# A change to a kernel

A Trainium2 kernel in raw Bass. Each change is traced through the code before it is run; then its result is given, and at the end why.

## The inputs

From the reference program:

~~~python
D_MODEL = 1024
BATCH = 1
SEQ = 512
DEPTH = 1
CHUNK = 64
D_RNN = 1024
RNN_BLOCKS = 16
RNN_BLOCK_DIM = D_RNN // RNN_BLOCKS
CONV_WIDTH = 4
LRU_C = 8.0
N_HEADS = 16
N_KV_HEADS = 4
HEAD_DIM = 64
D_ATTN = N_HEADS * HEAD_DIM
D_KV = N_KV_HEADS * HEAD_DIM
IDX_HEADS = 8
IDX_DIM = 64
TOPK_MAX = 256
D_FF = 4 * D_MODEL
N_BRANCHES = 2
EPS = 1e-6
SPLITS = (D_RNN, D_RNN, D_ATTN, D_KV, D_KV, IDX_HEADS * IDX_DIM, IDX_DIM, IDX_HEADS, N_BRANCHES * D_MODEL)
D_IN = D_RNN + D_RNN + D_ATTN + D_KV + D_KV + IDX_HEADS * IDX_DIM + IDX_DIM + IDX_HEADS + N_BRANCHES * D_MODEL
MEM_LEN = 256
GLA_HEADS = 4
GLA_DK = 64
GLA_DV = 128
GLA_RANK = 16
GLA_TAU = 16.0
GLA_CHUNK = 64
SWA_HEADS = 8
SWA_KV_HEADS = 2
SWA_DH = 64
WINDOW = 128
REL_BUCKETS = 32
REL_MAX_DIST = 128
CROSS_HEADS = 4
CROSS_DH = D_MODEL // CROSS_HEADS
D_FF_2 = 2816
CONV_WIDTH_2 = 3
GLA_KW = GLA_HEADS * GLA_DK
GLA_VW = GLA_HEADS * GLA_DV
SWA_QW = SWA_HEADS * SWA_DH
SWA_KVW = SWA_KV_HEADS * SWA_DH
def setup_inputs(seed=0):
    out = dict(first_inputs(seed))
    for name, value in second_inputs(seed + 1).items():
        if name != "x":
            out[name + "_2"] = value
    return out
def setup_inputs(seed=0):
    import zlib
    import numpy as np
    out = dict(_drawn_inputs(seed))
    spreads = {}
    factors = {'norm1_w': 3.591,
     'rg_ba': 8.0,
     'rg_bx': 8.0,
     'q_norm_w': 8.0,
     'k_norm_w': 8.0,
     'idx_k_norm_w': 6.307,
     'gate_b': 8.0,
     'norm2_w': 2.814,
     'norm_mix_2': 4.761,
     'b_alpha_2': 3.636,
     'gla_gain_2': 8.0,
     'sinks_2': 45.048,
     'norm_cross_2': 8.0,
     'norm_mem_2': 8.0,
     'norm_ffn_2': 15.76,
     'conv_b_2': 32.405,
     'norm_final_2': 8.076}
    for name, (base, spread) in spreads.items():
        noise = np.random.default_rng([zlib.crc32(name.encode()), seed]).standard_normal(out[name].shape)
        drawn = base * np.exp(spread * noise) if base else spread * noise
        out[name] = __import__('jax').numpy.asarray(drawn.astype(out[name].dtype))
    for name, factor in factors.items():
        out[name] = (out[name] * factor).astype(out[name].dtype)
    return out
~~~

## The kernel

This version passes the check below. Parts that the changes do not touch are left out, as marked.

~~~python
from contextlib import ExitStack
import numpy as np
import concourse.bass as bass
from concourse import mybir
F32 = mybir.dt.float32
F32R = mybir.dt.float32r
BF16 = mybir.dt.bfloat16
I32 = mybir.dt.int32
ALU = mybir.AluOpType
ACT = mybir.ActivationFunctionType
AX = mybir.AxisListType.X
ds = bass.ds
P = 128
T = 512
D = 1024
KT = D // P
QT = T // P
MEM = 256
EPS = 1e-6
SLOTS = 4
PIECES = 4
# ... lines 22 to 33 left out
J_OUT2 = 156
# ... lines 35 to 63 left out
    def did(self, ins):
        ins.then_inc(self.sem, 1)
        self.n += 1
# ... lines 67 to 76 left out
def build(nc, w_all, x_t, mem_t, vecs, consts, rg_w, consts2, row_table, out):
    with ExitStack() as ctx:
        def sb(name, shape, dt=F32):
            return ctx.enter_context(nc.sbuf_tensor(name, shape, dt))
        def sem(name):
            return ctx.enter_context(nc.semaphore(name))
        raw = sb("w_raw", [P, SLOTS, KT * P])
        w_hi = sb("w_hi", [P, SLOTS, KT * P], F32R)
        w_lo = sb("w_lo", [P, SLOTS, KT * P], F32R)
        a_hi = sb("a_hi", [P, KT, T], F32R)
        a_lo = sb("a_lo", [P, KT, T], F32R)
        b_hi = sb("b_hi", [P, KT, T], F32R)
        b_lo = sb("b_lo", [P, KT, T], F32R)
        vec = sb("vec", [P, NVEC])
        cst = sb("cst", [P, 4 * P + 8])
        ident = cst[:, 0:P]
# ... lines 93 to 101 left out
        sq = sb("sq", [P, 2, T])
# ... lines 103 to 105 left out
        arena = sb("arena", [P, 38, T])
        x = arena[:, 30:38, :]
        def tiles(i, n=1):
            return arena[:, i:i + n, :]
        def flat(ap):
            return ap.rearrange("p a b -> p (a b)")
# ... lines 112 to 134 left out
        ra = [arena[:, 17, :], arena[:, 18, :]]
        rt = [arena[:, 8, :], arena[:, 19, :]]
        rgw = flat(tiles(24, 4)).rearrange("p (f c) -> p f c", c=2 * P)
        in2 = tiles(0, 19)
        in2_tile = [12] + list(range(12)) + list(range(13, 19))
        c2 = flat(tiles(27, 2))
        w_alpha = c2[:, 0:256]
        rel_rows = c2[:, 256:384]
        bucket = c2[:, 384:768]
        g_qd = tiles(19, 2)
        g_ki = tiles(23, 2)
        g_ke = tiles(25, 2).rearrange("p a b -> p (a b)").rearrange("p (t c) -> p t c", c=256)
        g_bc = tiles(27, 2)
        g_e = arena[:, 29, :]
        g_vt = [arena[:, i, :].rearrange("p (t c) -> p t c", c=P) for i in (27, 28, 29, 0)]
# ... lines 150 to 160 stand in the diff
        c_k = flat(tiles(8, 4)).rearrange("p (k c) -> p k c", c=MEM)
        c_v = flat(tiles(12, 4)).rearrange("p (e c) -> p e c", c=D)
        c_p = [flat(tiles(i, 2)).rearrange("p (n c) -> p n c", c=MEM) for i in (22, 24)]
        c_pt = [[arena[:, i, :] for i in pair] for pair in ((20, 21), (26, 27), (0, 1), (2, 3))]
        c_vt = flat(tiles(16, 4)).rearrange("p (k c) -> p k c", c=MEM)
        memx = flat(tiles(20, 4)).rearrange("p (k c) -> p k c", c=MEM)
        rstd_m = arena[:, 28, 0:MEM]
        f_u = [flat(tiles(i, 2))[:, 0:PAD + T] for i in (0, 2)]
        f_c = [arena[:, 4, :], arena[:, 5, :]]
        f_s = arena[:, 6, :]
        f_h = arena[:, 7, :]
        o_out = tiles(8, 8)
        job_ps = [ctx.enter_context(nc.psum_tensor(f"job{i}", [P, T], F32)) for i in range(2)]
        s_ps = [ctx.enter_context(nc.psum_tensor(f"score{i}", [P, T], F32)) for i in range(3)]
        t_ps = [ctx.enter_context(nc.psum_tensor(f"turn{i}", [P, T], F32)) for i in range(2)]
        o_ps = ctx.enter_context(nc.psum_tensor("o", [P, T], F32))
# ... lines 177 to 182 left out
        def bank(k):
# ... lines 184 to 186 left out
        raw_landed = [sem(f"raw_landed{i}") for i in range(SLOTS)]
        x_landed = [sem(f"x_landed{i}") for i in range(4)]
        SEMS = {}
        def s(name):
            if name not in SEMS:
                SEMS[name] = sem(name)
            return SEMS[name]
        def vcol(name, i=0, n=1):
            if isinstance(i, int):
                return vec[:, VEC[name] + i:VEC[name] + i + n]
            return vec[:, ds(i + VEC[name], n)]
# ... lines 198 to 201 left out
        def _(sp):
            for sl in range(SLOTS):
                if sl >= 1:
                    sp.wait_ge(x_landed[sl], 16)
                sp.dma_start(raw[:, sl], w_all[sl]).then_inc(raw_landed[sl], 16)
            with sp.Fori(1, J_END // SLOTS) as i:
                for sl in range(SLOTS):
                    sp.wait_ge(s("lo_ready"), i * (SLOTS * PIECES) + (sl + 1 - SLOTS) * PIECES)
                    sp.dma_start(raw[:, sl], w_all[ds(i * SLOTS + sl, 1)].rearrange("a p c -> p (a c)")).then_inc(
# ... lines 211 to 216 left out
        def _(pool):
            with pool.Fori(0, J_END // SLOTS) as i:
                for sl in range(SLOTS):
                    pool.wait_ge(s("hi_ready"), i * SLOTS + (sl + 1))
                    for piece in range(PIECES):
                        c = slice(piece * KT * P // PIECES, (piece + 1) * KT * P // PIECES)
                        nc.gpsimd.tensor_tensor(w_lo[:, sl, c], raw[:, sl, c], w_hi[:, sl, c].bitcast(F32),
                                                ALU.subtract).then_inc(s("lo_ready"), 1)
# ... lines 225 to 232 left out
        w_max = [small[:, 32 + 4 * i:36 + 4 * i] for i in range(2)]
        w_sum = [small[:, 40 + 4 * i:44 + 4 * i] for i in range(2)]
        w_snk = [small[:, 48 + 4 * i:52 + 4 * i] for i in range(2)]
        w_inv = [small[:, 56 + 4 * i:60 + 4 * i] for i in range(2)]
        neg_sinks = small[:, 64:72]
        @block.tensor
        def _(pe):
            mm, tp = nc.tensor.matmul, nc.tensor.transpose
            def block_of(k, kts, hi, lo, n=T, last=7, pieces=False):
                sl, ps = k % SLOTS, bank(k)
                for kt in kts:
                    if pieces and kt % (KT // PIECES) == 0:
                        pe.wait_ge(s("lo_ready"), k * PIECES + kt * PIECES // KT + 1)
# ... lines 246 to 252 left out
            def open_job(k, m=0):
                if not early(k, m):
                    pe.wait_ge(s("lo_ready"), m * (4 * PIECES) + (k + 1) * PIECES)
                if not (isinstance(m, int) and k + 4 * m < 5):
                    pe.wait_ge(s("job_taken"), 4 * m + (k - 1) if k > 6 else 2)
            def job(k, hi, lo, m=0, n=T, last=7, tiles_ready=None):
                open_job(k, m)
                if tiles_ready is None:
                    block_of(k, range(last + 1), hi, lo, n, last, early(k, m)).then_inc(s("job_done"), 1)
                    return
                counts, base = tiles_ready
                for kt in range(last + 1):
                    pe.wait_ge(counts, base + kt + 1)
                    ins = block_of(k, [kt], hi, lo, n, last, early(k, m))
                ins.then_inc(s("job_done"), 1)
# ... lines 268 to 274 left out
            def spread(ps, col, tokens=QT, rows=slice(0, P)):
                for t in range(tokens):
                    ins = mm(ps[rows, t * P:t * P + P],
                             rcol[:, t, col:col + 1].to_broadcast([P, rows.stop - rows.start]),
                             ident, start=True, stop=True)
# ... lines 280 to 427 left out
            with pe.Fori(1, 4) as g:
# ... lines 429 to 431 left out
                with pe.Fori(0, 2) as i:
                    for c in range(4):
                        job(J_FF + 8 + c, a_hi, a_lo, m=g * 4 + i,
                            tiles_ready=(s("flo_ready"), g * 8) if c == 0 else None)
# ... lines 436 to 443 left out
            pe.wait_ge(s("job_taken"), J_IN2 + 1)
            mm(s_ps[2][:, 0:384], rel_rows, bucket, start=True, stop=True).then_inc(s("rel_mm"), 1)
# ... lines 446 to 449 left out
            pe.wait_ge(s("job_taken"), J_IN2 + 9)
# ... lines 451 to 497 left out
            def go_spread(h):
                pe.wait_ge(s("go_inv"), h + 1)
                if h >= 2:
                    pe.wait_ge(s("go_normed"), h - 1)
                spread(job_ps[h % 2], 4 + h).then_inc(s("go_spread"), 1)
            for c2 in range(2):
                pe.wait_ge(s("at_ready"), 2 * c2 + 2)
                if c2 == 1:
# ... lines 506 to 508 left out
                    pe.wait_ge(s("go_ready"), 2)
                    pe.wait_ge(s("go_sq"), 2)
                for half in range(2):
                    h = 2 * c2 + half
                    for t in range(QT):
                        c = slice(t * P, t * P + P)
                        mm((o_ps, s_ps[1])[half][:, c], g_vt[h][:, t, :], g_at[h][:, c], start=t == 0, stop=False,
                           skip_group_check=True)
                for n in range(1, 8):
                    for half in range(2):
                        r = slice(64 * half, 64 * half + 64)
                        c = slice(64 * n, 64 * n + 64)
                        ins = mm((o_ps, s_ps[1])[half][:, c], g_st[r, c2, n, :], g_qd[r, c2, c],
                                 start=False, stop=n == 7, skip_group_check=True)
                        if n == 7:
                            ins.then_inc(s("go_mm"), 1)
            in2_jobs(18, 1)
            go_square_sum(2)
            go_square_sum(3)
            pe.wait_ge(s("job_taken"), J_OUT2)
            go_spread(0)
            go_spread(1)
            for t in range(QT):
                ins = tp(t_ps[0][:, t * P:t * P + P], in2[:, 18, t * P:t * P + P], ident)
            ins.then_inc(s("sv_turned"), 1)
            def bias_band(c):
                mm(t_ps[(c + 1) % 2][:], flip, s_toep[:, 2 * c:2 * c + 2, :], start=True, stop=True).then_inc(
# ... lines 536 to 541 stand in the diff
            for c in (2, 3):
# ... lines 543 to 593 stand in the diff
            for c in range(2, 8):
                job(J_QC + c, b_hi, b_lo)
            job(J_MEM, a_hi, a_lo, n=MEM, tiles_ready=(s("memlo_ready"), 0))
            pe.wait_ge(s("memacc_done"), 8)
            sum_stat(acc, 20, ones2, 2).then_inc(s("norm_sum"), 1)
            norm_job(5, J_MEM + 1, a_hi, a_lo, MEM, 2)
            def cross_scores(c):
                pe.wait_ge(s("job_taken"), J_MEM + 2 * c + 2)
                if c >= 2:
                    pe.wait_ge(s("cr_exp"), 4 * (c - 1))
                for q in range(QT):
                    for e in range(2):
                        ins = mm(banks[c % 2][q // 2][:, q % 2 * 256:q % 2 * 256 + 256],
# ... lines 607 to 609 left out
            def turn_values(c):
                pe.wait_ge(s("job_taken"), J_MEM + 8 + 2 * c + 2)
# ... lines 612 to 628 left out
            def cross_values(c):
                pe.wait_ge(s("cv_ready"), c + 1)
                for k in range(2):
                    if c >= 1:
                        pe.wait_ge(s("clo_ready"), 2 * c + k - 1)
                    else:
                        pe.wait_ge(s("job_taken"), J_OC - 1 + k)
# ... lines 636 to 672 left out
            k, done = J_FF2, 0
            for gi, g in enumerate(FF2_GROUPS):
# ... lines 675 to 683 left out
                k, done = k + 2 * g, done + g
                open_job(k)
                for kt in range(g - 2):
                    pe.wait_ge(s("hlo_ready"), done - g + kt + 1)
# ... lines 688 to 690 left out
                for kt in (g - 2, g - 1):
                    pe.wait_ge(s("hlo_ready"), done - g + kt + 1)
                    ins = block_of(k, [kt], a_hi, a_lo, last=g - 1)
                ins.then_inc(s("job_done"), 1)
                block_of(k + 1, range(g - 2, g), a_hi, a_lo, last=g - 1).then_inc(s("job_done"), 1)
# ... lines 696 to 708 left out
        def _(act):
            fn = nc.scalar.activation
            def split(k, m=0):
                sl = k % SLOTS
                act.wait_ge(raw_landed[sl], 16 * m + 16 * (k // SLOTS + 1))
                if not (isinstance(m, int) and k + 4 * m < SLOTS):
                    act.wait_ge(s("job_done"), 4 * m + (k - 3))
                fn(w_hi[:, sl], raw[:, sl], ACT.Copy).then_inc(s("hi_ready"), 1)
# ... lines 717 to 727 left out
            def prep(n, f, name, hi):
                square_tile(n, f, x[:, f, :])
                fn(hi[:, f, :], x[:, f, :], ACT.Copy, scale=vcol(name, f)).then_inc(s("xhi_ready"), 1)
# ... lines 731 to 764 left out
            fn(iw, t_ps[1][:].rearrange("p (t c) -> p t c", c=P)[:, :, 64:72], ACT.Copy,
               scale=float((64 ** -0.5) * (8 ** -0.5))).then_inc(s("iw_ready"), 1)
# ... lines 767 to 797 left out
            def conv_head(f):
# ... lines 799 to 802 left out
                fn(rc[u], rx[u][:, PAD:PAD + T], ACT.Identity, scale=vcol("conv_w", f + 24),
                   bias=vcol("conv_b", f)).then_inc(s("conv_head"), 1)
# ... lines 805 to 869 left out
            for p in range(8):
# ... lines 871 to 881 left out
                fn(gate, gate, ACT.Tanh, scale=0.5, bias=scol(48, p)).then_inc(s("gate_ready"), 1)
                take_turned(p)
                act.wait_ge(s("att_pv"), p + 1)
                fn(y_att[:, p, :], o_ps[:], ACT.Copy).then_inc(s("att_out"), 1)
# ... lines 886 to 888 left out
            with act.Fori(0, 2) as i:
                for c in range(4):
                    split(J_G1 + 3 + c, i)
                    fn(at(b_hi, i * 4 + c), at(y_att, i * 4 + c), ACT.Copy).then_inc(s("yhi_ready"), 1)
                    act.wait_ge(s("job_taken"), i * 4 + (J_G1 + c + 1))
                    fn(at(sg1, i * 4 + c), at(sg1, i * 4 + c), ACT.Tanh, scale=0.5,
                       bias=scol(56, i * 4 + c)).then_inc(s("sg_ready"), 1)
            with act.Fori(0, 2) as i:
                for c in range(4):
                    split(J_OA + 3 + c, i)
                    act.wait_ge(s("mix_ready"), i * 4 + (c + 1))
                    fn(at(a_hi, i * 4 + c), at(mix, i * 4 + c), ACT.Copy, scale=0.5).then_inc(s("mhi_ready"), 1)
            for f in range(8):
                split(J_OUT + 3 + f)
                act.wait_ge(s("job_taken"), J_OUT + f + 1)
                prep(1, f, "norm2", b_hi)
            def ff_hidden(c, g, i):
                n = g * 8 + i * 4 + (c + 1)
                act.wait_ge(s("job_taken"), g * 16 + i * 4 + (J_FF + c + 1))
# ... lines 908 to 933 left out
            for f in range(8):
                split(J_FF + 59 + f)
                act.wait_ge(s("job_taken"), J_FF + 57 + f)
# ... lines 937 to 944 left out
            fn(row_sb[:, 0:384], s_ps[2][:, 0:384], ACT.Copy).then_inc(s("rel_row"), 1)
# ... lines 946 to 948 left out
            for c in range(2):
                act.wait_ge(s("z_min"), c + 1)
                fn(sq[:, c, :], s_ps[c][:], ACT.Abs, bias=vcol("b_alpha", c)).then_inc(s("gla_ln"), 1)
            act.wait_ge(s("gla_ln"), 2)
            for c in range(2):
                fn(sq[:, c, :], sq[:, c, :], ACT.Exp, scale=-1.0).then_inc(s("gla_ln"), 1)
            act.wait_ge(s("gla_ln"), 4)
            for c in range(2):
                fn(sq[:, c, :], sq[:, c, :], ACT.Ln, bias=1.0).then_inc(s("gla_ln"), 1)
            split(J_IN2 + 8)
            act.wait_ge(s("row_stored"), 16)
            for c in range(2):
# ... lines 961 to 963 left out
                else:
                    act.wait_ge(s("g_end_ready"), 1)
                    fn(g_dec, g_end, ACT.Exp, scale=1 / 16).then_inc(s("gla_dec"), 1)
                fn(g_e, g_bc[:, c, :], ACT.Exp, scale=1 / 16).then_inc(s("gla_exp"), 1)
                fn(sq[:, 0, :], g_bc[:, c, :], ACT.Exp, scale=-1 / 16).then_inc(s("gla_exp"), 1)
                act.wait_ge(s("gla_left"), c + 1)
                fn(sq[:, 1, :], sq[:, 1, :], ACT.Exp, scale=1 / 16).then_inc(s("gla_exp"), 1)
# ... lines 971 to 974 left out
            for h in range(4):
                if h == 2:
                    split(J_IN2 + 14)
                act.wait_ge(s("gv_turned"), h + 1)
                fn(g_vt[h], t_ps[h % 2][:].rearrange("p (t c) -> p t c", c=P), ACT.Copy).then_inc(
                    s("gvt_ready"), 1)
            split(J_IN2 + 15)
            for c in range(2):
                act.wait_ge(s("gk_turned"), c + 1)
                fn(g_ke[:, :, c * P:c * P + P], t_ps[c][:].rearrange("p (t c) -> p t c", c=P),
                   ACT.Copy).then_inc(s("get_ready"), 1)
            for k in range(16, 20):
                split(J_IN2 + k)
                if k == 17:
                    act.wait_ge(s("job_taken"), J_IN2 + 13)
# ... lines 990 to 997 stand in the diff
            def go_square_root(h):
                act.wait_ge(s("go_sum"), h + 1)
                fn(rcol[:, :, 4 + h], go_sums[h][:, :, 0], ACT.Sqrt, scale=1.0 / P, bias=eps).then_inc(s("go_root"), 1)
            go_take(0)
            go_take(1)
            go_square_root(0)
            split(J_IN2 + 20)
            go_square_root(1)
            go_take(2)
            go_take(3)
            split(J_IN2 + 21)
            act.dma_start(s_toep, bass.AP(row_table.tensor, 0, [[1, P], [384, 8], [1, 256]])).then_inc(
                s("toep_landed"), 16)
            go_square_root(2)
            go_square_root(3)
            def bias_copy(c):
                act.wait_ge(s("bias_mm"), c + 1)
                fn(s_bias[:, 2 * c:2 * c + 2, :], t_ps[(c + 1) % 2][:].rearrange("p (h c) -> p h c", c=256),
# ... lines 1016 to 1060 stand in the diff
            norm_root(4)
            split(J_QC + 4)
            take_rstd(4)
            act.wait_ge(s("mem_landed"), 16)
            act.wait_ge(s("acc_done"), 32)
            for f in range(8):
                if f < 6:
                    split(J_QC + 5 + f)
                if f >= 2:
                    act.wait_ge(s("memacc_done"), f - 1)
                fn(sq[:, f % 2, 0:MEM], memx[:, f, :], ACT.Square).then_inc(s("memsq"), 1)
                fn(a_hi[:, f, 0:MEM], memx[:, f, :], ACT.Copy, scale=vcol("mem", f)).then_inc(s("memhi"), 1)
            split(J_MEM + 3)
# ... lines 1074 to 1079 left out
            def cross_exp(c):
                act.wait_ge(s("cr_max"), c + 1)
                for q in range(QT):
                    fn(c_p[c % 2][:, q, :], bank2[c % 2][q // 2][:, q % 2 * 256:q % 2 * 256 + 256], ACT.Exp,
                       bias=w_max[c % 2][:, q:q + 1], scale=1 / 16,
# ... lines 1085 to 1090 left out
            def take_turned(c):
                for e in range(2):
                    act.wait_ge(s("cr_turn"), 2 * c + e + 1)
                    fn(c_pt[c][e], t_ps[e][:], ACT.Copy).then_inc(s("cr_pt"), 1)
            def take_values(c):
                act.wait_ge(s("cv_turned"), c + 1)
                fn(c_v[:, :, 2 * c * P:(2 * c + 2) * P], t_ps[0][:].rearrange("p (e c) -> p e c", c=2 * P),
                   ACT.Copy).then_inc(s("cv_ready"), 1)
            def high_values(c):
                for k in range(2):
                    act.wait_ge(s("cr_pv"), 2 * c + k + 1)
                    fn(a_hi[:, 2 * c + k, :], job_ps[k][:], ACT.Copy).then_inc(s("chi_ready"), 1)
# ... lines 1103 to 1133 left out
            for f in range(8):
                split(J_OC + 3 + f)
                act.wait_ge(s("job_taken"), J_OC + f + 1)
                prep(4, f, "ffn", b_hi)
            def ff2_pair(p, job0, i, f, m):
                for u in range(2):
                    act.wait_ge(s("job_taken"), i * 4 + (job0 + u + 1))
                    col = i * 2 + (22 * u + p)
                    fn(f_c[u], f_u[u][:, PAD:PAD + T], ACT.Identity, scale=vcol("conv_w2", col + 88),
                       bias=vcol("conv_b2", col)).then_inc(s("f_head"), 1)
# ... lines 1144 to 1146 left out
                fn(at(a_hi, i * 2 + f), f_h, ACT.Copy).then_inc(s("hhi_ready"), 1)
            k, done = J_FF2, 0
            for gi, g in enumerate(FF2_GROUPS):
# ... lines 1150 to 1163 left out
                k, done = k + 2 * g, done + g
# ... lines 1165 to 1181 left out
        def _(dve):
            v = nc.vector
            st = Steps(dve, s("dve_step"))
            did, settle = st.did, st.wait
            def stt(out_, a, sc, b, op0=ALU.mult, op1=ALU.mult):
                return v.scalar_tensor_tensor(out=out_, in0=a, scalar=sc, in1=b, op0=op0, op1=op1)
            def tt(out_, a, b, op):
                return v.tensor_tensor(out_, a, b, op)
            def ts(out_, a, s1, s2=None, op0=ALU.mult, op1=ALU.bypass):
                if s2 is None:
                    return v.tensor_scalar(out_, a, s1, None, op0)
                return v.tensor_scalar(out_, a, s1, s2, op0, op1)
            def done(k, m=0):
                dve.wait_ge(s("job_done"), 4 * m + (k + 1))
# ... lines 1196 to 1209 left out
            def prep(n, f, name, hi, lo):
                add_square(n, f)
                lo_part(n, f, name, hi, lo)
# ... lines 1213 to 1423 left out
            def add_to_x(k, f):
                done(k)
                tt(x[:, f, :], x[:, f, :], job_ps[k % 2][:], ALU.add).then_inc(s("job_taken"), 1)
                dve.wait_ge(s("job_taken"), k + 1)
# ... lines 1428 to 1431 left out
            def ff_hidden(c, g, i):
# ... lines 1433 to 1437 left out
                stt(act_t[:, c % 2, :], job_ps[k % 2][:], 0.0, rstd[:], ALU.max, ALU.mult).then_inc(
# ... lines 1439 to 1442 left out
            def ff_down(c, g, i):
                done(J_FF + 8 + c, g * 4 + i)
                xf = at(x, i * 4 + c)
                tt(xf, xf, job_ps[(J_FF + c) % 2][:], ALU.add).then_inc(s("job_taken"), 1)
# ... lines 1447 to 1466 left out
            def take_in2(first, n=1):
                for k in range(first, first + n):
                    take(J_IN2 + k, in2[:, in2_tile[k], :])
# ... lines 1470 to 1472 left out
            for c in range(2):
                ts(g_bc[:, c, :], s_ps[c][:], vcol("b_alpha", c), 0.0, ALU.add, ALU.min).then_inc(
# ... lines 1475 to 1496 left out
            for c in range(2):
# ... lines 1498 to 1500 left out
                tt(sq[:, 1, :].rearrange("p (n c) -> p n c", c=64),
                   g_end[:, c, :].unsqueeze(2).to_broadcast([P, 8, 64]), bc8, ALU.subtract).then_inc(
# ... lines 1503 to 1505 left out
                tt(g_ki[:, c, :], in2[:, 2 + c, :], sq[:, 0, :], ALU.mult).then_inc(s("g_ki_ready"), 1)
# ... lines 1507 to 1509 left out
                tt(in2[:, 2 + c, :], in2[:, 2 + c, :], sq[:, 1, :], ALU.mult).then_inc(s("gk_end"), 1)
# ... lines 1511 to 1515 left out
            for h in range(4):
# ... lines 1517 to 1519 left out
                v.copy_predicated(g_at[h].rearrange("p (t c) -> p t c", c=P),
                                  in_chunk.bitcast(I32).unsqueeze(1).to_broadcast([P, QT, P]),
                                  (s_ps + s_ps)[h][:].rearrange("p (t c) -> p t c", c=P)).then_inc(
                    s("at_ready"), 1)
            dve.wait_ge(s("gla_dec"), 1)
            for n in range(7):
                dve.wait_ge(s("state_mm"), n // 2 + 1)
                if n >= 1:
                    dve.wait_ge(s("state_taken"), n)
                    settle()
                if n in (2, 4, 6):
                    take_in2(12 + n // 2)
                for h in range(4):
                    r = slice(64 * (h % 2), 64 * (h % 2) + 64)
                    new, add = g_st[r, h // 2, n + 1, :], t_ps[n % 2][r, h * P:h * P + P]
                    if n == 0:
                        ins = v.tensor_copy(new, add)
                    else:
                        ins = stt(new, g_st[r, h // 2, n, :], g_dec[r, h // 2, n:n + 1], add, ALU.mult, ALU.add)
# ... lines 1539 to 1613 stand in the diff
                dve.wait_ge(s("memsq"), f + 1)
                if f == 0:
                    v.tensor_copy(acc[:, 0:MEM], sq[:, 0, 0:MEM]).then_inc(s("memacc_done"), 1)
                else:
                    dve.wait_ge(s("memacc_done"), f)
                    tt(acc[:, 0:MEM], acc[:, 0:MEM], sq[:, f % 2, 0:MEM], ALU.add).then_inc(s("memacc_done"), 1)
                dve.wait_ge(s("memhi"), f + 1)
                stt(a_lo[:, f, 0:MEM], memx[:, f, :], vcol("mem", f), a_hi[:, f, 0:MEM].bitcast(F32), ALU.mult,
                    ALU.subtract).then_inc(s("memlo_ready"), 1)
            norm_inverse(5, 2)
            def cross_max(c):
                dve.wait_ge(s("cr_mm"), c + 1)
                for b in range(2):
                    did(v.tensor_reduce(w_max[c % 2][:, 2 * b:2 * b + 2],
                                        banks[c % 2][b][:].rearrange("p (q c) -> p q c", c=MEM), AX, ALU.max))
                settle()
                ts(w_max[c % 2], w_max[c % 2], -1.0 / 16).then_inc(s("cr_max"), 1)
            def cross_inverse(c):
                dve.wait_ge(s("cr_exp"), 4 * c + 4)
                v.reciprocal(w_inv[c % 2], w_sum[c % 2]).then_inc(s("cr_inv"), 1)
# ... lines 1634 to 1667 left out
            def ff2_pair(p, job0, i, f, m):
                for u in range(2):
                    take(job0 + u, f_u[u][:, PAD:PAD + T], m=i)
                    dve.wait_ge(s("job_taken"), i * 4 + (job0 + u + 1))
                    for j in range(2):
                        dve.wait_ge(s("f_head"), i * 4 + (2 * m + u + 1)) if j == 0 else settle()
# ... lines 1674 to 1680 left out
                tt(f_h, f_s, f_c[1], ALU.mult).then_inc(s("f_prod"), 1)
                dve.wait_ge(s("hhi_ready"), i * 2 + (m + 1))
                dve.wait_ge(s("f_prod"), i * 2 + (m + 1))
                tt(at(a_lo, i * 2 + f), f_h, at(a_hi, i * 2 + f).bitcast(F32), ALU.subtract).then_inc(
                    s("hlo_ready"), 1)
            k, before = J_FF2, 0
            for gi, g in enumerate(FF2_GROUPS):
# ... lines 1688 to 1690 left out
                first = 1 if gi == 0 else 0
# ... lines 1692 to 1697 left out
                if gi < len(FF2_GROUPS) - 1:
                    with dve.Fori(0, 2) as i:
                        for c in range(4):
                            done(k + c, i)
                            xf = at(x, i * 4 + c)
                            tt(xf, xf, job_ps[(k + c) % 2][:], ALU.add).then_inc(s("job_taken"), 1)
# ... lines 1704 to 1712 left out
            for f in range(8):
                stt(o_out[:, f, :], x[:, f, :], vcol("final", f), t_ps[0][:]).then_inc(s("out_ready"), 1)
def pack(w, cols=None):
    k, c = w.shape
    if c % P:
        w = np.concatenate([w, np.zeros((k, P - c % P), w.dtype)], axis=1)
    return w.reshape(k // P, P, -1, P).transpose(2, 1, 0, 3).reshape(-1, P, k)
# ... lines 1720 to 1722 left out
    return np.stack([a, b], axis=1).reshape((-1,) + a.shape[1:])
def layout(i):
# ... lines 1725 to 1727 left out
    rx, rg, q, k, v, iq, ik, iw, g = np.split(w, cuts, axis=1)
    heads = [h for t in range(8) for h in heads_of_tile(t)]
    q = q.reshape(D, 16, 64)[:, heads].reshape(D, D)
    w_oa = i["w_o_attn"][0].reshape(16, 64, D)[heads].reshape(D, D)
    ff_in = pack(i["w_ff_in"][0])
    ff_out = i["w_ff_out"][0]
    jobs = [pack(np.concatenate([ik, iw], axis=1)), pack(iq), pack(k), pack(q),
            interleave(pack(rx), pack(rg)), pack(v), interleave(pack(g[:, :D]), pack(i["w_o_rnn"][0])), pack(g[:, D:]),
            pack(w_oa), pack(i["w_out"][0])]
    for n in range(4):
        jobs += [ff_in[8 * n:8 * n + 8], pack(ff_out[D * n:D * n + D])]
    w2 = i["w_in_2"][0]
    gq, gk, gv, gr, ga, sq, sk, sv = np.split(w2, np.cumsum((256, 256, 512, 512, 16, 512, 128)), axis=1)
    swa = [t + 4 * half for t in range(4) for half in range(2)]
# ... lines 1742 to 1749 stand in the diff
    for g8 in FF2_GROUPS:
        jobs.append(interleave(up[n:n + g8], up[22 + n:22 + n + g8]))
        rows = down[P * n:P * (n + g8)]
        rows = np.concatenate([rows, np.zeros((D - rows.shape[0], D), f32)], axis=0)
        jobs.append(pack(rows))
        n += g8
    w_all = np.concatenate(jobs, axis=0)
    assert w_all.shape == (J_END, P, D), w_all.shape
    two = lambda a: np.concatenate([a, a])[:, None]
    vecs = [columns(i["norm1_w"][0]), columns(i["conv_w"][0].reshape(-1)), columns(i["conv_b"][0]),
            columns(i["rg_ba"][0]), columns(i["rg_bx"][0]), columns(i["rg_lambda"][0]), two(i["q_norm_w"][0]),
            two(i["k_norm_w"][0]), two(i["idx_k_norm_w"][0]), columns(i["gate_b"][0].reshape(-1)),
            columns(i["norm2_w"][0]), columns(i["norm_mix_2"][0]), columns(i["b_alpha_2"][0]),
            i["gla_gain_2"][0][:, None], np.broadcast_to(i["sinks_2"][0], (P, 8)), columns(i["norm_cross_2"][0]),
# ... lines 1764 to 1774 left out
    first = (p < 64) + 0 * np.arange(64)
# ... lines 1776 to 1808 left out
~~~

## The check

Each version is built for the chip and then run in the instruction-level simulator with its race detector on. The run must end, and the outputs must be finite and agree with the reference within bounds. A version can fail by a data race, a semaphore race, a deadlock, NaN or inf, wrong values, a read of memory that it has not written, or a refusal by the build. The simulator fills memory that was never written with NaN and refuses most reads of bytes that still belong to an earlier tile. The race detector takes semaphore waits and drains, with what follows from them, as order. Queue order serves between TensorE's matmuls and transposes, except in the row-tile case below; on another engine it does not order a compute instruction's write after an earlier compute instruction's read, whatever the distance. It also counts as data races, when nothing orders them, two engines on one PSUM bank and 32-partition quadrant, reads included; two matmuls from different row tiles of one tiling mode into one bank and quadrant; and two Pool instructions in which different Q7 cores both read or both write the same 16 partitions, the cores being counted from each operand's start partition. A wait on an engine's compute instruction covers its earlier compute instructions. Most reads of SBUF or PSUM bytes last written under another tensor's name are refused, padding included.

## Change 1, to the kernel above

~~~diff
--- before.py
+++ after.py
@@ -150,11 +150,12 @@
         g_st = flat(tiles(4, 4)).rearrange("p (a n c) -> p a n c", a=2, c=P)
         g_at = [arena[:, i, :] for i in (1, 2, 3, 12)]
         g_o = tiles(23, 4)
-        s_kz = tiles(2, 2)
-        s_vz = tiles(17, 2).rearrange("p g (t c) -> p g t c", c=P)
+        s_k = arena[:, 17, :]
+        s_v = arena[:, 18, :].rearrange("p (t c) -> p t c", c=P)
         s_bias = flat(tiles(4, 4)).rearrange("p (h c) -> p h c", c=256)
         s_toep = flat(tiles(19, 4)).rearrange("p (h c) -> p h c", c=256)
-        s_p = [flat(tiles(i, 2)).rearrange("p (n c) -> p n c", c=256) for i in (19, 21)]
+        s_p = [[[arena[:, i, :].rearrange("p (n c) -> p n c", c=256) for i in head] for head in heads]
+               for heads in (((19, 20), (21, 22)), ((2, 3), (12, 29)))]
         s_pt = [flat(tiles(i, 2)).rearrange("p (n c) -> p n c", c=P) for i in (27, 0)]
         row_sb = arena[:, 29, :]
         c_q = tiles(0, 8)
@@ -536,6 +537,7 @@
                     s("bias_mm"), 1)
             pe.wait_ge(s("toep_landed"), 16)
             pe.wait_ge(s("go_root"), 4)
+            pe.wait_ge(s("go_ready"), 4)
             bias_band(0)
             pe.wait_ge(s("swa_values"), 1)
             bias_band(1)
@@ -543,51 +545,91 @@
                 pe.wait_ge(s("bias_ready"), c - 1)
                 bias_band(c)
             banks = ((s_ps[0], s_ps[1]), (s_ps[2], o_ps))
-            def swa_scores(n):
-                t, half = n // 2, n % 2
-                if n >= 2:
-                    pe.wait_ge(s("swa_max"), 4 * (n - 1))
+            def swa_scores(t):
+                if t >= 1:
+                    pe.wait_ge(s("swa_max"), 8 * t)
                 for b in range(QT):
                     k0 = max(b - 1, 0) * P
                     c0 = b % 2 * 256 + (P if b == 0 else 0)
-                    ins = mm(banks[n % 2][b // 2][:, c0:b % 2 * 256 + 256], in2[:, 13 + t, b * P:b * P + P],
-                             s_kz[:, half, k0:(b + 1) * P], start=True, stop=True)
-                ins.then_inc(s("swa_mm"), 1)
-            pe.wait_ge(s("swa_keys"), 1)
+                    for half in range(2):
+                        r = slice(64 * half, 64 * half + 64)
+                        ins = mm(banks[half][b // 2][:, c0:b % 2 * 256 + 256], in2[r, 13 + t, b * P:b * P + P],
+                                 s_k[r, k0:(b + 1) * P], start=True, stop=True)
+                    if b % 2 == 1:
+                        ins.then_inc(s("swa_mm"), 1)
+            def swa_turn(t, half, c):
+                n = 4 * t + 2 * half + c
+                pe.wait_ge(s("swa_prob"), n + 1)
+                pe.wait_ge(s("swa_pt"), n)
+                for b in (2 * c, 2 * c + 1):
+                    for e in range(2):
+                        if b == 0 and e == 0:
+                            continue
+                        ins = tp(t_ps[0][:, (b % 2 * 2 + e) * P:(b % 2 * 2 + e + 1) * P],
+                                 s_p[t % 2][half][c][:, b % 2, e * P:e * P + P], ident)
+                ins.then_inc(s("swa_turn"), 1)
+            def swa_values(t):
+                pe.wait_ge(s("swa_pt"), 4 * t + 4)
+                if t >= 1:
+                    pe.wait_ge(s("y2lo_ready"), 4 + t)
+                for kb in range(QT):
+                    last = min(kb + 2, QT)
+                    for half in range(2):
+                        r = slice(64 * half, 64 * half + 64)
+                        ins = mm(t_ps[1][r, kb * P:last * P], s_v[:, kb, r],
+                                 s_pt[half][:, 2 * kb + 1:2 * kb + 1 + last - kb, :], start=kb == 0,
+                                 stop=kb == 3, skip_group_check=True)
+                ins.then_inc(s("swa_pv"), 1)
+            def half_job(j, c, kts):
+                sl = (J_OUT2 + j) % SLOTS
+                for kt in kts:
+                    f = j // 4 * 4 + kt
+                    pe.wait_ge(s("y2lo_ready"), f + 1)
+                    w = slice((4 * c + kt) * P, (4 * c + kt) * P + P)
+                    mm(job_ps[c][:], w_hi[:, sl, w], a_hi[:, f, :], start=kt == 0, stop=False)
+                    mm(job_ps[c][:], w_hi[:, sl, w], a_lo[:, f, :], start=False, stop=False)
+                    ins = mm(job_ps[c][:], w_lo[:, sl, w], a_hi[:, f, :], start=False, stop=kt == 3)
+                return ins
+            def open_half(j, c):
+                if c == 0:
+                    pe.wait_ge(s("lo_ready"), (J_OUT2 + j + 1) * PIECES)
+                    pe.wait_ge(s("half_taken"), j)
+                else:
+                    pe.wait_ge(s("job_taken"), J_OUT2 + j)
             swa_scores(0)
-            swa_scores(1)
-            swa_scores(2)
             go_spread(2)
             go_spread(3)
-            for n in range(8):
-                t, half = n // 2, n % 2
-                pe.wait_ge(s("swa_prob"), 2 * n + 2)
-                if n >= 1:
-                    pe.wait_ge(s("swa_pt"), 2 * n)
-                for c in range(2):
-                    for b in (2 * c, 2 * c + 1):
-                        for e in range(2):
-                            if b == 0 and e == 0:
-                                continue
-                            ins = tp(t_ps[c][:, (b % 2 * 2 + e) * P:(b % 2 * 2 + e + 1) * P],
-                                     s_p[n % 2][:, b, e * P:e * P + P], ident)
-                    ins.then_inc(s("swa_turn"), 1)
-                if n < 5:
-                    swa_scores(n + 3)
-                pe.wait_ge(s("swa_pt"), 2 * n + 2)
-                if n == 0:
-                    pe.wait_ge(s("go_normed"), 4)
-                if half == 0 and t >= 2:
-                    pe.wait_ge(s("y2lo_ready"), 3 + t)
-                for kb in range(QT):
-                    last = min(kb + 2, QT)
-                    ins = mm(job_ps[t % 2][:, kb * P:last * P], s_vz[:, half, kb, :],
-                             s_pt[n % 2][:, 2 * kb + 1:2 * kb + 1 + last - kb, :], start=half == 0 and kb == 0,
-                             stop=half == 1 and kb == 3, skip_group_check=True)
-                ins.then_inc(s("swa_pv"), 1)
-            job(J_OUT2, a_hi, a_lo, tiles_ready=(s("y2lo_ready"), 0))
-            for c in range(1, 8):
-                job(J_OUT2 + c, a_hi, a_lo)
+            pe.wait_ge(s("go_normed"), 4)
+            for t in range(4):
+                open_half(t, 0)
+                half_job(t, 0, (0, 1))
+                if t >= 1:
+                    swa_values(t - 1)
+                if t < 3:
+                    swa_scores(t + 1)
+                swa_turn(t, 0, 0)
+                half_job(t, 0, (2, 3)).then_inc(s("half_done"), 1)
+                swa_turn(t, 0, 1)
+                open_half(t, 1)
+                half_job(t, 1, (0, 1))
+                swa_turn(t, 1, 0)
+                half_job(t, 1, (2,))
+                swa_turn(t, 1, 1)
+                half_job(t, 1, (3,)).then_inc(s("job_done"), 1)
+            swa_values(3)
+            for j in range(4, 8):
+                open_half(j, 0)
+                if j == 4:
+                    half_job(j, 0, (0, 1, 2))
+                    open_half(j, 1)
+                    half_job(j, 1, (0, 1, 2))
+                    half_job(j, 0, (3,)).then_inc(s("half_done"), 1)
+                    half_job(j, 1, (3,)).then_inc(s("job_done"), 1)
+                    continue
+                half_job(j, 0, range(4)).then_inc(s("half_done"), 1)
+                open_half(j, 1)
+                half_job(j, 1, range(4)).then_inc(s("job_done"), 1)
+            pe.wait_ge(s("half_taken"), 8)
             job(J_QC, b_hi, b_lo, tiles_ready=(s("xlo_ready"), 24))
             norm_sum(3)
             norm_job(4, J_QC + 1, b_hi, b_lo)
@@ -990,8 +1032,7 @@
                     for h in range(4):
                         fn(in2[:, 8 + h, :], in2[:, 8 + h, :], ACT.Silu).then_inc(s("gr_silu"), 1)
             def go_take(h):
-                act.wait_ge(s("go_mm"), h + 1)
-                fn(g_o[:, h, :], (o_ps, s_ps[1])[h % 2][:], ACT.Copy).then_inc(s("go_ready"), 1)
+                act.wait_ge(s("go_ready"), h + 1)
                 if h >= 2:
                     act.wait_ge(s("go_sum"), h - 1)
                 fn(sq[:, h % 2, :], (o_ps, s_ps[1])[h % 2][:], ACT.Square).then_inc(s("go_sq"), 1)
@@ -1016,45 +1057,55 @@
                    ACT.Copy, scale=8.0).then_inc(s("bias_ready"), 1)
             bias_copy(0)
             act.wait_ge(s("sv_turned"), 1)
-            act.wait_ge(s("swa_zero"), 1)
-            v4 = t_ps[0][:].rearrange("p (t c) -> p t c", c=P)
-            fn(s_vz[:, 0, :, 0:64], v4[:, :, 0:64], ACT.Copy)
-            fn(s_vz[:, 1, :, 64:128], v4[:, :, 64:128], ACT.Copy).then_inc(s("swa_values"), 1)
+            fn(s_v, t_ps[0][:].rearrange("p (t c) -> p t c", c=P), ACT.Copy).then_inc(s("swa_values"), 1)
             for c in range(1, 4):
                 bias_copy(c)
-            def swa_exp(n):
-                t, half = n // 2, n % 2
+            def swa_exp(t, half):
                 head = t + 4 * half
                 for b in range(QT):
                     c = slice(P if b == 0 else 0, 256)
-                    act.wait_ge(s("swa_max"), 4 * n + b + 1)
-                    fn(s_p[half][:, b, c], s_p[half][:, b, c], ACT.Exp, bias=w_max[half][:, b:b + 1], scale=-1.0,
+                    pp = s_p[t % 2][half][b // 2][:, b % 2, c]
+                    act.wait_ge(s("swa_max"), 8 * t + 4 * half + b + 1)
+                    fn(pp, pp, ACT.Exp, bias=w_max[half][:, b:b + 1], scale=-1.0,
                        accum_out=w_sum[half][:, b:b + 1]).then_inc(s("swa_exp"), 1)
                 fn(w_snk[half], w_max[half], ACT.Exp, bias=vcol("sinks", head)).then_inc(s("swa_exp"), 1)
-            swa_exp(0)
-            swa_exp(1)
-            for n in range(8):
-                act.wait_ge(s("swa_turn"), 2 * n + 1)
-                if n >= 2:
-                    act.wait_ge(s("swa_pv"), n - 1)
-                fn(s_pt[n % 2][:, 1:4, :], t_ps[0][:, P:T].rearrange("p (b c) -> p b c", c=P),
-                   ACT.Copy).then_inc(s("swa_pt"), 1)
-                act.wait_ge(s("swa_turn"), 2 * n + 2)
-                fn(s_pt[n % 2][:, 4:8, :], t_ps[1][:].rearrange("p (b c) -> p b c", c=P),
-                   ACT.Copy).then_inc(s("swa_pt"), 1)
-                if n < 6:
-                    swa_exp(n + 2)
-                if n < 2:
-                    for f in (2 * n, 2 * n + 1):
-                        act.wait_ge(s("go_normed"), f + 1)
-                        fn(a_hi[:, f, :], g_o[:, f, :], ACT.Copy).then_inc(s("y2hi"), 1)
-                if n % 2 == 1:
-                    act.wait_ge(s("swa_pv"), n + 1)
-                    fn(a_hi[:, 4 + n // 2, :], job_ps[n // 2 % 2][:], ACT.Copy).then_inc(s("y2hi"), 1)
-            for f in range(8):
-                split(J_OUT2 + 3 + f)
-                act.wait_ge(s("job_taken"), J_OUT2 + f + 1)
-                prep(3, f, "cross", b_hi)
+            def take_turn(t, half):
+                for c in range(2):
+                    n = 4 * t + 2 * half + c
+                    act.wait_ge(s("swa_turn"), n + 1)
+                    if t >= 1:
+                        act.wait_ge(s("swa_pv"), t)
+                    first = 1 - c
+                    fn(s_pt[half][:, 4 * c + first:4 * c + 4, :],
+                       t_ps[0][:, first * P:T].rearrange("p (b c) -> p b c", c=P), ACT.Copy).then_inc(s("swa_pt"), 1)
+            def y2_high(f):
+                if f < 4:
+                    act.wait_ge(s("go_normed"), f + 1)
+                    fn(a_hi[:, f, :], g_o[:, f, :], ACT.Copy).then_inc(s("y2hi"), 1)
+                else:
+                    act.wait_ge(s("swa_pv"), f - 3)
+                    fn(a_hi[:, f, :], t_ps[1][:], ACT.Copy).then_inc(s("y2hi"), 1)
+            y2_high(0)
+            y2_high(1)
+            swa_exp(0, 0)
+            swa_exp(0, 1)
+            y2_high(2)
+            y2_high(3)
+            for t in range(4):
+                split(J_OUT2 + 3 + t)
+                if t >= 1:
+                    y2_high(3 + t)
+                for half in range(2):
+                    take_turn(t, half)
+                    if t < 3:
+                        swa_exp(t + 1, half)
+            y2_high(7)
+            for j in range(4, 8):
+                split(J_OUT2 + 3 + j)
+                act.wait_ge(s("half_taken"), j + 1)
+                prep(3, 2 * j - 8, "cross", b_hi)
+                act.wait_ge(s("job_taken"), J_OUT2 + j + 1)
+                prep(3, 2 * j - 7, "cross", b_hi)
             act.wait_ge(s("y2lo_ready"), 8)
             act.dma_start(memx, mem_t.rearrange("k p t -> p k t")).then_inc(s("mem_landed"), 16)
             split(J_QC + 3)
@@ -1539,75 +1590,99 @@
                     if h < 3:
                         did(ins)
                 ins.then_inc(s("state_taken"), 1)
-            take_in2(16, 3)
+            def go_take(h):
+                dve.wait_ge(s("go_mm"), h + 1)
+                dve.wait_ge(s("gr_silu"), h + 1)
+                stt(g_o[:, h, :], (o_ps, s_ps[1])[h % 2][:], vcol("gla"), in2[:, 8 + h, :]).then_inc(s("go_ready"), 1)
+            take_in2(16)
+            go_take(0)
+            go_take(1)
+            take_in2(17)
+            go_take(2)
+            go_take(3)
+            take_in2(18)
             for h in range(4):
                 dve.wait_ge(s("go_root"), h + 1)
                 v.reciprocal(rcol[:, :, 4 + h], rcol[:, :, 4 + h]).then_inc(s("go_inv"), 1)
-            did(v.memset(s_kz, 0.0))
-            settle()
-            did(v.tensor_copy(s_kz[0:64, 0, :], in2[0:64, 17, :]))
-            v.tensor_copy(s_kz[64:128, 1, :], in2[64:128, 17, :]).then_inc(s("swa_keys"), 1)
-            dve.wait_ge(s("sv_turned"), 1)
-            dve.wait_ge(s("swa_keys"), 1)
-            v.memset(s_vz, 0.0).then_inc(s("swa_zero"), 1)
             def go_norm(h):
                 dve.wait_ge(s("go_spread"), h + 1)
-                did(stt(g_o[:, h, :], g_o[:, h, :], vcol("gla"), job_ps[h % 2][:]))
-                dve.wait_ge(s("gr_silu"), h + 1)
-                settle()
-                tt(g_o[:, h, :], g_o[:, h, :], in2[:, 8 + h, :], ALU.mult).then_inc(s("go_normed"), 1)
+                dve.wait_ge(s("go_ready"), h + 1)
+                tt(g_o[:, h, :], g_o[:, h, :], job_ps[h % 2][:], ALU.mult).then_inc(s("go_normed"), 1)
             did(ts(neg_sinks, vcol("sinks", 0, 8), -1.0))
             dve.wait_ge(s("bias_ready"), 4)
             settle()
             banks = ((s_ps[0], s_ps[1]), (s_ps[2], o_ps))
-            def swa_max(n):
-                t, half = n // 2, n % 2
-                head, pp, bank = t + 4 * half, s_p[half], banks[half]
+            def swa_max(t, half):
+                head = t + 4 * half
                 bias = s_bias[:, head, :]
-                dve.wait_ge(s("swa_mm"), n + 1)
-                if n >= 2:
-                    dve.wait_ge(s("swa_turn"), 2 * (n - 1))
                 for b in range(QT):
+                    if b % 2 == 0:
+                        dve.wait_ge(s("swa_mm"), 2 * t + b // 2 + 1)
                     c = slice(P if b == 0 else 0, 256)
-                    v.tensor_tensor_reduce(pp[:, b, c], bank[b // 2][:, b % 2 * 256 + c.start:b % 2 * 256 + 256],
+                    v.tensor_tensor_reduce(s_p[t % 2][half][b // 2][:, b % 2, c],
+                                           banks[half][b // 2][:, b % 2 * 256 + c.start:b % 2 * 256 + 256],
                                            bias[:, c], -0.125, neg_sinks[:, head:head + 1], ALU.add, ALU.min,
                                            w_max[half][:, b:b + 1]).then_inc(s("swa_max"), 1)
-            def swa_inverse(n):
-                half = n % 2
-                dve.wait_ge(s("swa_exp"), 5 * n + 5)
+            def swa_inverse(t, half):
+                dve.wait_ge(s("swa_exp"), 10 * t + 5 * half + 5)
                 did(tt(w_inv[half], w_sum[half], w_snk[half], ALU.add))
                 settle()
                 did(v.reciprocal(w_inv[half], w_inv[half]))
                 settle()
-                pp = s_p[half]
-                tt(pp[:, 1:4, :], pp[:, 1:4, :], w_inv[half][:, 1:4].unsqueeze(2).to_broadcast([P, 3, 256]),
-                   ALU.mult).then_inc(s("swa_prob"), 1)
-                ts(pp[:, 0, P:256], pp[:, 0, P:256], w_inv[half][:, 0:1]).then_inc(s("swa_prob"), 1)
+                for b in range(QT):
+                    pp = s_p[t % 2][half][b // 2][:, b % 2, P if b == 0 else 0:256]
+                    ins = ts(pp, pp, w_inv[half][:, b:b + 1])
+                    if b % 2 == 1:
+                        ins.then_inc(s("swa_prob"), 1)
+                    else:
+                        did(ins)
             def y2_low(f):
                 dve.wait_ge(s("y2hi"), f + 1)
-                tt(a_lo[:, f, :], g_o[:, f, :] if f < 4 else job_ps[f % 2][:], a_hi[:, f, :].bitcast(F32),
+                tt(a_lo[:, f, :], g_o[:, f, :] if f < 4 else t_ps[1][:], a_hi[:, f, :].bitcast(F32),
                    ALU.subtract).then_inc(s("y2lo_ready"), 1)
-            swa_max(0)
+            def add_half(j, c):
+                f = 2 * (j % 4) + c
+                if c == 0:
+                    dve.wait_ge(s("half_done"), j + 1)
+                else:
+                    done(J_OUT2 + j)
+                tt(x[:, f, :], x[:, f, :], job_ps[c][:], ALU.add).then_inc(
+                    s("half_taken") if c == 0 else s("job_taken"), 1)
             go_norm(0)
             go_norm(1)
-            swa_max(1)
-            swa_inverse(0)
+            swa_max(0, 0)
             go_norm(2)
-            swa_max(2)
             go_norm(3)
-            for n in range(1, 8):
-                swa_inverse(n)
-                if n in (2, 3):
-                    y2_low(2 * n - 4)
-                    y2_low(2 * n - 3)
-                if n in (4, 5, 6):
-                    y2_low(n)
-                if n < 6:
-                    swa_max(n + 2)
+            y2_low(0)
+            y2_low(1)
+            swa_max(0, 1)
+            y2_low(2)
+            y2_low(3)
+            for t in range(4):
+                swa_inverse(t, 0)
+                swa_inverse(t, 1)
+                if t >= 1:
+                    add_half(t - 1, 1)
+                    y2_low(3 + t)
+                if t < 3:
+                    swa_max(t + 1, 0)
+                add_half(t, 0)
+                if t < 3:
+                    swa_max(t + 1, 1)
+            add_half(3, 1)
             y2_low(7)
-            for f in range(8):
-                add_to_x(J_OUT2 + f, f)
-                prep(3, f, "cross", b_hi, b_lo)
+            for j in range(4, 8):
+                for c in range(2):
+                    f = 2 * (j % 4) + c
+                    if j == 4 and c == 0:
+                        dve.wait_ge(s("half_taken"), 4)
+                        dve.wait_ge(s("job_taken"), J_OUT2 + 4)
+                    add_half(j, c)
+                    if c == 0:
+                        dve.wait_ge(s("half_taken"), j + 1)
+                    else:
+                        dve.wait_ge(s("job_taken"), J_OUT2 + j + 1)
+                    prep(3, f, "cross", b_hi, b_lo)
             norm_inverse(4)
             for f in range(8):
                 take(J_QC + f, c_q[:, f, :])
@@ -1742,8 +1817,11 @@
     sq = sq.reshape(D, 8, 64)[:, swa].reshape(D, 512)
     wo2 = i["w_out_2"][0]
     wo2 = np.concatenate([wo2[:512], wo2[512:].reshape(8, 64, D)[swa].reshape(512, D)], axis=0)
-    jobs += [pack(a) for a in (ga, gq, gk, gv, gr, sq, sk, sv, wo2, i["w_q_c_2"][0], i["w_k_c_2"][0],
-                               i["w_v_c_2"][0], i["w_o_c_2"][0])]
+    jobs += [pack(a) for a in (ga, gq, gk, gv, gr, sq, sk, sv)]
+    out2 = pack(wo2)
+    for rows in (slice(0, 512), slice(512, 1024)):
+        jobs.append(np.concatenate([out2[0::2, :, rows], out2[1::2, :, rows]], axis=2))
+    jobs += [pack(a) for a in (i["w_q_c_2"][0], i["w_k_c_2"][0], i["w_v_c_2"][0], i["w_o_c_2"][0])]
     up = pack(i["w_up_2"][0])
     down = i["w_down_2"][0]
     n = 0
~~~

### Trace

1. The diff, in order.
- Buffers: `s_kz`/`s_vz` become `s_k` (arena 17) and `s_v` (18). `s_p` becomes two sets: tiles 19–22 for even t, and 2, 3, 12, 29 for odd t.
- PE: adds `go_ready` 4. Scores run per pair t with K=64 row slices. Turns use `t_ps[0]`, values `t_ps[1]`, and `half_job`/`open_half` use `job_ps[c]` with `half_done`/`half_taken`.
- ACT: `go_take` only squares, `s_v` gets one copy, and exp/turn/y2/prep are reordered.
- DVE: `go_take` writes `g_o`, `go_norm` is one multiply, and `add_half` accumulates into x.
- Host: the `wo2` jobs are split by contraction halves.

2. Operand sources. `in2_tile[13..18]` is 13..18, so arena 17 holds sk and 18 holds sv. PE has waited for `job_taken` J_OUT2, so `s_k` and the query tiles are written. ACT writes `s_v` over tile 18 after `sv_turned`, which follows the PE reads. PE waits for `swa_values` 1 before any use of `s_v`. Rows 0:64 of tile t hold head t and rows 64:128 hold head t+4, matching the host order `swa`. The removed zero fills have no remaining reader.

3. DVE `go_take(h)` waits for `go_mm` h+1 and `gr_silu` h+1, reads one PSUM bank, and writes tiles 23–26. `g_ki` and `g_ke` lie there, and their PE reads precede `go_mm`. ACT squares the same bank only after `go_ready` h+1, so the two reads do not meet. PE refills at c2=1 after `go_ready` 2 and `go_sq` 2. `swa_scores(0)` follows `go_root` 4 and `go_ready` 4, which close both readers. `go_norm` waits for `go_ready`, closing the same-engine read after write. The product of output, gain, silu and rstd is unchanged.

4. Could `take_in2(16)` before `go_take` form a cycle? The `in2_jobs` calls for 16 and 17 are in left-out lines. Printed lines give job 18 after both groups, and `take_in2(17)` sits between the groups. No cycle can be shown.

5. Scores: can two row tiles meet in a bank? Half 0 writes s_ps[0], s_ps[1]; half 1 writes s_ps[2], o_ps. They never share one. `swa_mm` rises at b=1 and b=3, two per t. DVE reads the b//2=0 banks after 2t+1 while PE writes the others. Reuse waits for `swa_max` 8t: 8, 16, 24. The last value, 24, covers t=2's second half.

6. `s_p` reuse. At t=0 tiles 19–22 held `s_toep`, and DVE waited for `bias_ready` 4. At t=1 tiles 2, 3, 12 were `g_at` and 29 was `g_vt[2]`; `go_mm` 4 covers their readers. At t=2 `swa_max(2,0)` waits for `swa_mm` 5, issued in PE's t=1 pass after all t=0 turns. At t=3 `swa_mm` 7 follows the t=1 turns. Block b=0, columns 0:128, is neither written nor turned.

7. Small columns. `swa_max(t+1,half)` overwrites `w_max[half]` after both inverses waited for `swa_exp` 10t+10. ACT rewrites `w_sum` and `w_snk` after a `swa_max` that DVE issued behind those inverses. Rewriting `w_inv` needs DVE's older reads closed: `swa_exp` at t+1 followed a later DVE `swa_max`, so the chain covers them.

8. Turns. n=4t+2half+c waits for `swa_prob` n+1 and `swa_pt` n. The first is 1 and 0, a middle one (t=1, half=1, c=0) is n=6 with 7 and 6, the last is 16 and 15. DVE raises `swa_prob` at b=1 and 3. ACT copies `s_pt` 1:4 or 4:8. `s_pt[half]` is rewritten after `swa_pv` t. Values read 1:3, 3:5, 5:7, 7:8, all written.

9. Values. The halves use full K and M=64 into partitions 0–63 and 64–127 of `t_ps[1]`. The Trainium skill's PSUM page makes the start clear local to the written quadrants, so half 1's start leaves half 0 alone. kb=1 adds in columns 128:256 and overwrites in 256:384. Reuse waits for `y2lo_ready` 4+t, after both ACT's copy and DVE's subtraction.

10. Weights. Job j<4 holds output tiles 2j and 2j+1 with rows 0:512; j≥4 holds rows 512:1024. Slice `(4*c+kt)*P` and f=`j//4*4+kt` match; the target is 2(j%4)+c. Eight jobs keep J_END.

11. `job_ps` reuse. j=0 follows `go_normed` 4. Then bank 0 waits for `half_taken` j and bank 1 for `job_taken` J_OUT2+j. Before J_QC, `half_taken` 8 closes bank 0; J_QC+1 needs `job_taken` J_QC. Second x additions wait for `half_taken` 4 and `job_taken` J_OUT2+4.

12. Deadlock at the start. ACT does `y2_high(0)`, `(1)`, then exp(0,0), needing `swa_max` 4. DVE does `go_norm(0)`, `(1)`, `swa_max(0,0)`, `go_norm(2)`, `(3)`, `y2_low(0)`, `(1)`, `swa_max(0,1)`. PE's spreads 2 and 3 need `go_normed` 1 and 2. ACT then supplies y2hi 3 and 4. This advances.

13. Deadlock at t=1. ACT's split(J_OUT2+4) needs job_done J_OUT2+1; PE reaches it after turn n=3 with `swa_pt` 3, already given. PE then does `swa_values(0)` with `swa_pt` 4, and `swa_scores(2)` with `swa_max` 16, which DVE gives after `add_half(0,0)`. DVE's `add_half(0,1)` and `y2_low(4)` follow. At the end `y2_high(7)` needs `swa_pv` 4, PE's next work after job 3. Then j=4 waits for `y2lo_ready` 8, and split(+8) needs job_done J_OUT2+5. No circle.

14. Later overlays. The `memx` DMA (20–23) waits for `y2lo_ready` 8, behind the last uses of `s_p` and `g_o`. ACT's prep(3,f) goes in f order after the matching `half_taken` or `job_taken`, and DVE's prep follows the same order.

15. Weighing: no fault was found. The riskiest new access is the rewrite of `s_p` at t+2, closed by `dve.wait_ge(s("swa_mm"), 2 * t + b // 2 + 1)`. The residual doubt is the left-out placement of in2 jobs 16 and 17. The forecast is a pass.

Verdict before the run: it passes the check (chance of passing: 82 in 100).

### Result

The version passed the check.

## Why change 1 passed

A near version failed with a data race:

~~~text
PsumBankConflict: PSUM bank conflict (core 0): DVE READ(o) and the earlier Activation READ(o) both use PSUM bank 7, partitions 0-31, and nothing orders them: the earlier instruction is Activation instruction #574 and engine DVE is only synchronized with Activation instructions through #568.
Prior Instruction I-7895 : ACT Activation wait:S[go_mm]>=1 out=[dt.float32@sq_set:[[1024, 128], [1, 512]]] in=[dt.float32@o_set:[[512, 128], [1, 512]], 0, 1, 0] func=ActivationFunctionType.Square  update:S[go_sq]++1
[cut]
~~~

From that version to this one:

~~~diff
--- before.py
+++ after.py
@@ -630,4 +630,5 @@
                 open_half(j, 1)
                 half_job(j, 1, range(4)).then_inc(s("job_done"), 1)
+            pe.wait_ge(s("half_taken"), 8)
             job(J_QC, b_hi, b_lo, tiles_ready=(s("xlo_ready"), 24))
             norm_sum(3)
@@ -1032,5 +1033,5 @@
                         fn(in2[:, 8 + h, :], in2[:, 8 + h, :], ACT.Silu).then_inc(s("gr_silu"), 1)
             def go_take(h):
-                act.wait_ge(s("go_mm"), h + 1)
+                act.wait_ge(s("go_ready"), h + 1)
                 if h >= 2:
                     act.wait_ge(s("go_sum"), h - 1)
~~~

The weakest place is PSUM bank reuse between ACT and DVE in the gated output. The change moves the evacuation to DVE: its `go_take(h)` waits for `go_mm` and reads `(o_ps, s_ps[1])[h % 2]`, while ACT squares the same bank.

In this version ACT waits with `act.wait_ge(s("go_ready"), h + 1)`, and DVE's read itself raises `go_ready`. For h = 2 and 3, PE refills the banks only after `go_ready` 2 and `go_sq` 2.

The near version had `act.wait_ge(s("go_mm"), h + 1)`, so `go_mm` released both readers. Its message names DVE READ(o) and Activation READ(o) in bank 7; the Activation is the Square with `S[go_mm]>=1`. The DVE side is cut and is likely the `stt` of `go_take(0)`. The deciding rule is in the task's check and in the Trainium skill's PSUM page: two engines on one bank and quadrant conflict, reads included.

The other differing line, `pe.wait_ge(s("half_taken"), 8)`, closes a second opening. Of the taken-counts, `open_job(J_QC)` asks only for `job_taken` J_OUT2+7, raised by `add_half(6, 1)`, and the first tile wait is `xlo_ready` 25, given at j = 4. Without the line PE could overwrite `job_ps[0]` before `add_half(7, 0)` reads it. That race was not run alone.

On a chip. No chip run of this version is shown, and a pass in the simulator leaves that open.

The trace in hindsight. Step 3 decided it: it placed ACT's square behind `go_ready` h+1 and found both readers closed before the refill and before `swa_scores(0)`. Step 11 closed the other risk with `half_taken` 8.

Step 15 calls the `s_p` rewrite the riskiest access; the near run broke at the shared bank of step 3, which the trace had closed without ranking it first. Step 4 rested on the left-out placement of in2 jobs 16 and 17. The pass settles that no cycle forms there in the simulator.

To carry over. When evacuation of a PSUM bank moves to another engine while the old engine still reads it, check that the second reader waits on the first reader's completion and not on the matmul's semaphore. When a bank gets a new taken-count, check that the next user of the bank waits on that count.
